# A change to a kernel

A Trainium2 kernel in raw Bass. Each change is traced through the code before it is run; then its result is given, and at the end why.

## The inputs

From the reference program:

~~~python
D_MODEL = 1024
BATCH = 1
SEQ = 1024
DEPTH = 2
CHUNK = 64
HEAD_DIM = 64
N_HEADS_A = 8
N_HEADS_B = 8
N_HEADS_C = 16
N_KV_HEADS_C = 2
LEFT_CHUNKS_A = 8
REL_CLIP = 256
Q_BLOCK = 128
WINDOW_C = 128
WINDOW_CHUNKS_C = WINDOW_C // CHUNK
ROPE_THETA = 10000.0
NORM_EPS = 1e-6
NEG_INF = -1e30
W_A = N_HEADS_A * HEAD_DIM
W_B = N_HEADS_B * HEAD_DIM
W_QC = N_HEADS_C * HEAD_DIM
W_KVC = N_KV_HEADS_C * HEAD_DIM
D_IN_AB = 3 * W_A + 3 * W_B + N_HEADS_B + (W_A + W_B)
D_IN_C = W_QC + 2 * W_KVC + W_QC
kernel_name = "hybrid_chunked_relbias_fox_swa_sink_encoder"
_drawn_inputs = setup_inputs
def setup_inputs(seed: int = 0) -> dict:
    key = jax.random.key(seed)
    ks = jax.random.split(key, 12)
    f32 = jnp.float32
    x = jax.random.normal(ks[0], (BATCH, SEQ, D_MODEL), f32)
    norm_0 = 1.0 + 0.05 * jax.random.normal(ks[1], (D_MODEL,), f32)
    w_in_0 = jax.random.normal(ks[2], (D_MODEL, D_IN_AB), f32) * D_MODEL ** -0.5
    rel_bias_0 = 0.1 * jax.random.normal(ks[3], (N_HEADS_A, 2 * REL_CLIP + 1), f32)
    f_bias_0 = 2.0 + 0.5 * jax.random.normal(ks[4], (N_HEADS_B,), f32)
    w_out_0 = jax.random.normal(ks[5], (W_A + W_B, D_MODEL), f32) * (W_A + W_B) ** -0.5
    norm_1 = 1.0 + 0.05 * jax.random.normal(ks[6], (D_MODEL,), f32)
    w_in_1 = jax.random.normal(ks[7], (D_MODEL, D_IN_C), f32) * D_MODEL ** -0.5
    sinks_1 = 0.5 * jax.random.normal(ks[8], (N_HEADS_C,), f32)
    w_out_1 = jax.random.normal(ks[9], (W_QC, D_MODEL), f32) * W_QC ** -0.5
    norm_f = 1.0 + 0.05 * jax.random.normal(ks[10], (D_MODEL,), f32)
    return {"x": x, "norm_0": norm_0, "w_in_0": w_in_0, "rel_bias_0": rel_bias_0,
            "f_bias_0": f_bias_0, "w_out_0": w_out_0, "norm_1": norm_1,
            "w_in_1": w_in_1, "sinks_1": sinks_1, "w_out_1": w_out_1, "norm_f": norm_f}
def setup_inputs(seed=0):
    import zlib
    import numpy as np
    out = dict(_drawn_inputs(seed))
    spreads = {}
    factors = {'norm_0': 3.143, 'rel_bias_0': 8.0, 'norm_1': 6.322, 'sinks_1': 8.0}
    for name, (base, spread) in spreads.items():
        noise = np.random.default_rng([zlib.crc32(name.encode()), seed]).standard_normal(out[name].shape)
        drawn = base * np.exp(spread * noise) if base else spread * noise
        out[name] = __import__('jax').numpy.asarray(drawn.astype(out[name].dtype))
    for name, factor in factors.items():
        out[name] = (out[name] * factor).astype(out[name].dtype)
    return out
~~~

## The kernel

This version passes the check below. Parts that the changes do not touch are left out, as marked.

~~~python
from contextlib import ExitStack
import concourse.bass as bass
from concourse import mybir
F32 = mybir.dt.float32
F32R = mybir.dt.float32r
ALU = mybir.AluOpType
ACT = mybir.ActivationFunctionType
P = 128
HD = 64
SEQ = 1024
DM = 1024
NT = SEQ // P
NK = DM // P
HALF = SEQ // 2
HEADS = 16
PAIRS = HEADS // 2
# ... lines 17 to 25 left out
HI, LO = 0, 1
TERMS = ((HI, HI), (HI, LO), (LO, HI))
# ... lines 28 to 39 left out
def ended_group(slot):
    if slot in (2, 4, 6, 8):
        return slot // 2 - 1
    return 4 + slot - 9 if slot >= 9 else None
def build_trunk(nc, x, norm_0, w_in_0, rel_bias_0, f_bias_0, w_out_0, norm_1, w_in_1, sinks_1,
                w_out_1, norm_f, c_ident, c_causal, c_window, c_rope, out):
# ... lines 46 to 49 left out
    y_dram = nc.dram_tensor("y_gated", (2, SEQ, DM), F32, kind="Internal").ap()
    x1_dram = nc.dram_tensor("x_mid", (SEQ, DM), F32, kind="Internal").ap()
    ctx = ExitStack()
    with ctx:
# ... lines 54 to 58 left out
        def at(name, shape, dt, offset):
            return nc.alloc_sbuf_tensor_at(name, shape, dt, offset=offset)
# ... lines 61 to 68 left out
        hT0 = at("hT0", [P, 2, NK, SEQ], F32R, R0)
        Wo0 = at("Wo0", [P, 2, NK, DM], F32R, R0)
# ... lines 71 to 73 left out
        SG1 = [at(f"SG1_{b}", [P, NT, P], F32, R0 + 40960 + 4096 * b) for b in range(2)]
        ROPE = at("ROPE", [P, NT, 2, HD], F32, R0 + 49152)
        R1 = R0 + 65536
        xt0 = at("xt0", [P, NT, DM], F32, R1)
        QZ0 = [at(f"QZ0_{b}", [P, 2, SEQ], F32R, R1 + 8192 * b) for b in range(2)]
        KX0 = [at(f"KX0_{b}", [P, 2, 2, SEQ], F32R, R1 + 16384 + 16384 * b) for b in range(2)]
        V0 = [at(f"V0_{b}", [P, NT, 2, P], F32R, R1 + 49152 + 8192 * b) for b in range(2)]
        SG0 = [at(f"SG0_{b}", [P, NT, P], F32, R1 + 65536 + 4096 * b) for b in range(2)]
        hT1 = at("hT1", [P, 2, NK, SEQ], F32R, R1)
        Wo1 = at("Wo1", [P, 2, NK, DM], F32R, R1)
        R2 = R1 + 73728
        Wslot = [at(f"W_{b}", [P, 2, NK, 2 * P], F32R, R2 + 16384 * b) for b in range(2)]
        WoRaw = at("WoRaw", [P, NK, DM], F32, R2)
        yT = [at(f"yT_{b}", [P, 2, NK, P], F32R, R2 + 16384 + 8192 * b) for b in range(2)]
# ... lines 88 to 96 stand in the diff
        HN = at("HN", [P, 2, DM], F32, R5)
        X1 = at("X1", [P, 2, DM], F32, R5)
        R6 = R5 + 8192
        BIAS = at("BIAS", [P, 2, SEQ], F32, R6)
        GB = at("GB", [P, DM], F32, R6)
        HN1 = at("HN1", [P, 2, DM], F32, R6)
        fz = at("fz", [8, SEQ], F32, R4)
        fe = at("fe", [8, SEQ], F32, R4 + 4096)
        fa = at("fa", [8, SEQ], F32, R5)
        fl = at("fl", [8, SEQ], F32, R5 + 4096)
        Wf = at("Wf", [P, NK, 8], F32, R6 + 4096)
        WfR = at("WfR", [P, 2, NK, 8], F32R, R6 + 4096 + 512)
        extrow = at("extrow", [8, EXT], F32, R6 + 4096 + 1024)
        fb = at("fb", [8, 1], F32, R6 + 4096 + 1024 + 4 * EXT)
        R7 = R6 + 8192
        Y = at("Y", [P, NT, P], F32, R7)
        GB1 = at("GB1", [P, DM], F32, R7)
# ... lines 114 to 145 left out
        S = [bank(f"S{i}") for i in range(3)]
# ... lines 147 to 168 left out
        s_raw = sem("raw_weights_loaded")
        s_wh = sem("weights_hi_written")
        s_w = sem("weights_split")
        s_gb = sem("norm_weights_loaded")
# ... lines 173 to 183 left out
        s_proj = sem("projection_group_done")
# ... lines 185 to 197 left out
        s_y = sem("y_written")
        s_ysum = sem("pv_halves_added")
        s_yst = [sem(f"y_tile_stored{i}") for i in range(NT)]
        s_qt = sem("rotated_transposed")
        s_qhi = sem("rotated_hi_written")
        s_qlo = sem("rotated_lo_written")
        s_nsk = sem("sinks_of_pair_ready")
        s_wor = [sem(f"raw_out_weights{i}") for i in range(4)]
        s_wohi = [sem(f"out_weights_hi{k}") for k in range(NK)]
        s_wolo = [sem(f"out_weights_lo{k}") for k in range(NK)]
        s_qr = sem("rope_products")
        s_rope = sem("rotated_ready")
        s_yt = [sem(f"y_tile_loaded{b}") for b in range(2)]
        s_xr = [sem(f"x_tile_loaded{b}") for b in range(2)]
        s_x1st = sem("x1_stored")
        s_mm = sem("out_projection_done")
        s_x1 = sem("x1_ready")
        def load_w(sp, n, blocks):
# ... lines 216 to 229 stand in the diff
        def blocks_of(n):
            if n < 2 * PAIRS:
                p = column_pair(n // 2)
                o = P * p if p < PAIRS_A else 3 * W_A + P * (p - PAIRS_A)
                if n % 2 == 0:
                    return [cols(w_in_0, o), cols(w_in_0, o + W_A)]
                return [cols(w_in_0, o + 2 * W_A), cols(w_in_0, GATE0 + P * p)]
            if n == 2 * PAIRS:
                return [cols(w_in_1, KC), cols(w_in_1, VC)]
            p = column_pair(n - 2 * PAIRS - 1)
            return [cols(w_in_1, P * p), cols(w_in_1, GATE1 + P * p)]
        BLK1 = 2 * PAIRS
        GRP1 = 12 * PAIRS
        CH1 = CHUNKS * PAIRS
        ST1 = 2 * NT * PAIRS
        PER = NK * len(TERMS)
# ... lines 246 to 249 left out
        pe, act, dve, pool, sp = nc.tensor, nc.scalar, nc.vector, nc.gpsimd, nc.sync
# ... lines 251 to 261 left out
        def pe_group0(g, base, blocks, m0, m1):
            for m in range(m0, m1):
                k, (a, b) = m // len(TERMS), TERMS[m % len(TERMS)]
                if m == 0:
                    if g in (0, 4):
                        pe.wait_ge(s_w, blocks + g // 4)
                    wait(pe, s_j, base + g - 1)
                if g < 4:
                    which, half = g % 2, g // 2
                    mm = nc.tensor.matmul(J[g % 2][:], Wslot[0][:, a, k, P * which:P * which + P],
                                          hT0[:, b, k, HALF * half:HALF * half + HALF],
                                          start=(m == 0), stop=(m == PER - 1))
                else:
                    t = g - 4
                    mm = nc.tensor.matmul(J[g % 2][:, 0:2 * P], hT0[:, a, k, P * t:P * t + P],
                                          Wslot[1][:, b, k, :], start=(m == 0), stop=(m == PER - 1))
                if m == PER - 1:
                    mm.then_inc(s_proj, 1)
        def act_group0(g, base, b):
            act.wait_ge(s_proj, base + g + 1)
            if g < 4:
                which, half = g % 2, g // 2
                tok = slice(HALF * half, HALF * half + HALF)
                for h in range(2):
# ... lines 286 to 289 left out
                    else:
                        ins = nc.scalar.activation(KX0[b][own, HI, h, tok], J[g % 2][own, :], ACT.Copy)
                ins.then_inc(s_jhi, 1)
            else:
                nc.scalar.activation(V0[b][:, g - 4, HI, :], J[g % 2][:, 0:P], ACT.Copy, scale=0.5)
                nc.scalar.activation(SG0[b][:, g - 4, :], J[g % 2][:, P:2 * P], ACT.Tanh, scale=0.5)\
                    .then_inc(s_jhi, 1)
        def dve_group0(g, base, b):
            dve.wait_ge(s_jhi, base + g + 1)
            if g < 4:
                which, half = g % 2, g // 2
                tok = slice(HALF * half, HALF * half + HALF)
                for h in range(2):
# ... lines 303 to 308 left out
                    else:
                        ins = nc.vector.tensor_tensor(KX0[b][own, LO, h, tok], J[g % 2][own, :],
                                                      KX0[b][own, HI, h, tok].bitcast(F32), ALU.subtract)
                ins.then_inc(s_j, 1)
            else:
                t = g - 4
                nc.vector.scalar_tensor_tensor(V0[b][:, t, LO, :], J[g % 2][:, 0:P], 0.5,
                                               V0[b][:, t, HI, :].bitcast(F32), ALU.mult, ALU.subtract)
# ... lines 317 to 325 left out
        def sp_bias(q):
            n, h = q // 2, q % 2
            if n % 2 == 0:
                wait(sp, s_bias, n + h)
                sp.dma_start(HK[:], bass.AP(ext_dram.tensor, EXT * (n + h) + CLIP + 1 - P,
                                            [[1, P], [1, 384]])).then_inc(s_hk, 16)
            else:
                wait(sp, s_sdone, CHUNKS // 2 * (q - 1))
                sp.dma_start(BIAS[:, h, :], bass.AP(cum_dram.tensor, SEQ * (n - 1 + h),
# ... lines 335 to 351 left out
        with nc.Block() as block:
# ... lines 353 to 370 left out
            def _(_pool):
# ... lines 372 to 377 left out
                nc.gpsimd.tensor_copy(WfR[:, HI], Wf[:]).then_inc(s_wf, 1)
                pool.wait_ge(s_wf, 1)
                nc.gpsimd.tensor_tensor(WfR[:, LO], Wf[:], WfR[:, HI].bitcast(F32),
# ... lines 381 to 386 left out
            def _(_act):
                act.dma_start(ident[:], c_ident).then_inc(s_const, 16)
                act.dma_start(trif, c_causal).then_inc(s_const, 16)
                act.dma_start(GB[:], bass.AP(norm_0.tensor, norm_0.offset, [[0, P], [1, DM]]))\
# ... lines 391 to 394 left out
                act.dma_start(relc[:], bass.AP(rel_bias_0.tensor, rel_bias_0.offset + 2 * CLIP,
# ... lines 396 to 398 left out
                act.dma_start(sinkc[:], bass.AP(sinks_1.tensor, sinks_1.offset, [[0, P], [1, HEADS]]))\
# ... lines 400 to 409 left out
                def hi(i):
                    for c in range(2):
                        act.wait_ge(s_ht, 2 * i + c + 1)
                        nc.scalar.activation(hT0[:, HI, 4 * c:4 * c + 4, P * i:P * i + P],
# ... lines 414 to 437 left out
            def _(_dve):
                dve.wait_ge(s_const, 48)
                def chain(n):
                    a = slice(TB * n, TB * n + TB)
                    dve.wait_ge(s_square, TB * n + TB)
                    nc.vector.tensor_scalar(var[:, a], ss[:, a], 1.0 / DM, EPS, ALU.mult, ALU.add)\
# ... lines 444 to 450 left out
                def lo(i):
                    for c in range(2):
                        dve.wait_ge(s_hthi, 2 * i + c + 1)
                        nc.vector.tensor_tensor(hT0[:, LO, 4 * c:4 * c + 4, P * i:P * i + P],
                                                T[c][:].rearrange("p (k t) -> p k t", k=4),
                                                hT0[:, HI, 4 * c:4 * c + 4, P * i:P * i + P].bitcast(F32),
# ... lines 457 to 515 left out
        def step_back(n, b, slot, lag, first):
            if slot >= lag:
                return (n, b, slot - lag) if slot - lag < 2 * NT else None
            return None if first else (n - 1, 1 - b, 2 * NT + slot - lag)
        def pe_window0(n, b, first, last):
            def scores(n, b, s):
# ... lines 522 to 526 left out
                for e, (j0, nj) in enumerate(STEPS[kind][s]):
# ... lines 528 to 532 left out
                    for hl in range(2):
                        mm = nc.tensor.matmul(o, q, KX0[b][:, hl, h, P * (k0 + j0):P * (k0 + j0 + nj)],
                                              start=(hl == HI), stop=(hl == LO and not diagonal))
# ... lines 536 to 549 left out
            def times_v(n, b, s):
# ... lines 551 to 554 left out
                for e, (j0, nj) in enumerate(STEPS[kind][s]):
                    c = chunk0(kind, s) + e
                    pe.wait_ge(s_lo, CHUNKS * n + c + 1)
                    for t in range(nj):
                        for pa in range(2):
                            mm = nc.tensor.matmul(PV[:, 0:P], PT[c % 2][:, pa, P * t:P * t + P],
                                                  V0[b][:, k0 + j0 + t, :, HD * h:HD * h + HD],
                                                  start=(j0 + t == 0 and pa == HI),
                                                  stop=(j0 + t == nk - 1 and pa == LO))
                    mm.then_inc(s_pv, 1)
            def project(slot, part):
                if last:
                    return
                if slot < NT:
                    m0 = PER // 4 * (2 * (slot % 2) + part)
                    pe_group0(slot // 2, 12 * (n + 1), 2 * (n + 1) + 1, m0, m0 + PER // 4)
                else:
                    m0 = PER // 2 * part
                    pe_group0(4 + slot - NT, 12 * (n + 1), 2 * (n + 1) + 1, m0, m0 + PER // 2)
            for slot in range(2 * NT + (2 if last else 0)):
                if slot < 2 * NT:
                    scores(n, b, slot)
                    project(slot, 0)
                step = step_back(n, b, slot, 2, first)
                if step:
                    times_v(*step)
                step = step_back(n, b, slot, 1, first)
                if step:
                    transposes(*step)
                if slot < 2 * NT:
                    project(slot, 1)
        def act_window0(n, b, first, last):
# ... lines 587 to 593 left out
            def hi(n, b, s):
                kind = KIND[b]
                for e, (j0, nj) in enumerate(STEPS[kind][s]):
                    c = chunk0(kind, s) + e
                    act.wait_ge(s_tr, CHUNKS * n + c + 1)
                    wait(act, s_pv, CHUNKS * n + c - 1)
                    nc.scalar.activation(PT[c % 2][:, HI, 0:P * nj], T[c % 2][:, 0:P * nj],
                                         ACT.Copy).then_inc(s_hi, 1)
            for slot in range(2 * NT + (2 if last else 0)):
                if slot == 0 and not first:
                    act_group0(11, 12 * n, b)
                if not last and ended_group(slot) is not None:
                    act_group0(ended_group(slot), 12 * (n + 1), 1 - b)
                step = step_back(n, b, slot, 1, first)
                if step and last:
                    hi(*step)
                if slot < 2 * NT:
# ... lines 611 to 618 stand in the diff
        def dve_window0(n, b, first, last):
            def rows(n, b, s):
                kind, h, i = KIND[b], s // NT, s % NT
                nk = key_tiles(kind, i)[1]
                if i == 0:
                    if kind == "A":
                        dve.wait_ge(s_bias, n + h + 1)
                    else:
                        dve.wait_ge(s_ck[h], 8 * n + 8)
                before = chunk0(kind, s - 1) if s >= 2 else \
                    chunk0(KIND[1 - b], 2 * NT + s - 1) - CHUNKS
                wait(dve, s_tr, CHUNKS * n + before)
                b0 = EXT - P * nk if kind == "A" else 0
                for e, (j0, nj) in enumerate(STEPS[kind][s]):
# ... lines 633 to 643 left out
            def lo(n, b, s):
# ... lines 645 to 647 left out
                for e, (j0, nj) in enumerate(STEPS[kind][s]):
                    c = chunk0(kind, s) + e
                    dve.wait_ge(s_hi, CHUNKS * n + c + 1)
                    nc.vector.tensor_tensor(PT[c % 2][:, LO, 0:P * nj], T[c % 2][:, 0:P * nj],
                                            PT[c % 2][:, HI, 0:P * nj].bitcast(F32),
                                            ALU.subtract).then_inc(s_lo, 1)
            def gated(n, b, s):
                kind, h, i = KIND[b], s // NT, s % NT
                st = 2 * NT * n + s
                dve.wait_ge(s_pv, CHUNKS * n + chunk0(kind, s + 1))
                nc.vector.tensor_reduce(ysum[:, 0:HD], PV[:, 0:P].rearrange("p (x d) -> p d x", x=2),
                                        mybir.AxisListType.X, ALU.add).then_inc(s_ysum, 1)
                if h == 0:
                    wait(dve, s_yst[i], 16 * n)
                dve.wait_ge(s_rinv, st + 1)
                dve.wait_ge(s_ysum, st + 1)
                nc.vector.scalar_tensor_tensor(Y[:, i, HD * h:HD * h + HD], ysum[:, 0:HD],
# ... lines 665 to 676 stand in the diff
                    dve_group0(ended_group(slot), 12 * (n + 1), 1 - b)
# ... lines 678 to 687 stand in the diff
        def dve_wo(Wo, k, layer):
            dve.wait_ge(s_wohi[k], layer + 1)
            nc.vector.tensor_tensor(Wo[:, LO, k, :], WoRaw[:, k, :], Wo[:, HI, k, :].bitcast(F32),
                                    ALU.subtract).then_inc(s_wolo[k], 1)
        def pool_wo(Wo, k, layer):
            pool.wait_ge(s_wor[k // 2], 16 * (layer + 1))
            nc.gpsimd.tensor_copy(Wo[:, HI, k, :], WoRaw[:, k, :]).then_inc(s_wohi[k], 1)
            pool.wait_ge(s_wohi[k], layer + 1)
            nc.gpsimd.tensor_tensor(Wo[:, LO, k, :], WoRaw[:, k, :], Wo[:, HI, k, :].bitcast(F32),
                                    ALU.subtract).then_inc(s_wolo[k], 1)
        def sp_wo(w_out, q):
            sp.dma_start(WoRaw[:, 2 * q:2 * q + 2, :],
                         w_out[2 * P * q:2 * P * q + 2 * P, :].rearrange("(k p) n -> p k n", p=P))\
                .then_inc(s_wor[q], 16)
        def rounds(eng, window):
            window(0, 0, True, False)
            window(1, 1, False, False)
            with eng.Fori(1, PAIRS // 2 - 1) as a:
                window(2 * a, 0, False, False)
                window(2 * a + 1, 1, False, False)
            window(PAIRS - 2, 0, False, False)
            window(PAIRS - 1, 1, False, True)
        with nc.Block() as block:
# ... lines 711 to 715 left out
                rounds(act, act_window0)
            @block.vector
            def _(_dve):
                rounds(dve, dve_window0)
            @block.sync
            def _(_sp):
                sp_bias(1)
                for n in range(PAIRS):
                    p = column_pair(n)
                    if 2 * n + 4 < 2 * PAIRS:
                        load_w(sp, 2 * n + 4, blocks_of(2 * n + 4))
                    if n + 1 < PAIRS:
                        sp_bias(2 * n + 2)
# ... lines 729 to 746 stand in the diff
                split_w(pool, 3, 12)
                for n in range(PAIRS):
                    if n % 2 == 1 and n + 1 < PAIRS:
                        pool_bias(2 * n + 2)
                    if 2 * n + 4 < 2 * PAIRS:
                        split_w(pool, 2 * n + 4, 12 * (n + 1) + 4)
                    if n % 2 == 1 and n + 1 < PAIRS:
                        pool_bias(2 * n + 3)
# ... lines 755 to 761 stand in the diff
            last = layer == 1
            with nc.Block() as block:
                @block.tensor
                def _(_pe):
                    def y_transposes(i):
                        pe.wait_ge(s_yt[i % 2], 16 * (4 * layer + i // 2 + 1))
                        for c in range(2):
                            if i >= 1:
                                pe.wait_ge(s_ytlo, b16 + 2 * i - 1 + c)
                            for k in range(4):
                                mm = nc.tensor.transpose(T[c][:, P * k:P * k + P],
                                                         YT[:, i % 2, P * (4 * c + k):P * (4 * c + k) + P],
                                                         ident[:])
                            mm.then_inc(s_ytr, 1)
                    def product(i, c):
# ... lines 777 to 780 left out
                        for k in range(NK):
                            if i == 0 and c == 0:
                                pe.wait_ge(s_wolo[k], layer + 1)
                            for n, (a, b) in enumerate(TERMS):
                                mm = nc.tensor.matmul(J[c][:], yT[i % 2][:, a, k, :],
                                                      Wo[:, b, k, HALF * c:HALF * c + HALF],
                                                      start=(k == 0 and n == 0),
                                                      stop=(k == NK - 1 and n == 2))
# ... lines 789 to 793 left out
                                pe.wait_ge(s_htlo, 16 + 2 * i - 1 + c)
                            for k in range(4):
                                mm = nc.tensor.transpose(S[c][:, P * k:P * k + P],
                                                         HN1[:, i % 2, P * (4 * c + k):P * (4 * c + k) + P],
                                                         ident[:])
                            mm.then_inc(s_ht, 1)
                    for j in range(NT + 2):
                        if j < NT:
                            y_transposes(j)
                        if 1 <= j <= NT:
                            product(j - 1, 0)
                            product(j - 1, 1)
                        if j >= 2 and not last:
# ... lines 807 to 814 stand in the diff
                                act.wait_ge(s_mm, b16 + 2 * j - 2)
                            for c in range(2):
                                act.wait_ge(s_ytr, b16 + 2 * j + c + 1)
                                nc.scalar.activation(yT[j % 2][:, HI, 4 * c:4 * c + 4, :],
                                                     T[c][:].rearrange("p (k t) -> p k t", k=4),
                                                     ACT.Copy).then_inc(s_ythi, 1)
                        if j >= 2 and not last:
                            i = j - 2
                            for c in range(2):
                                act.wait_ge(s_ht, 16 + 2 * i + c + 1)
                                nc.scalar.activation(hT1[:, HI, 4 * c:4 * c + 4, P * i:P * i + P],
                                                     S[c][:].rearrange("p (k t) -> p k t", k=4),
                                                     ACT.Copy).then_inc(s_hthi, 1)
                        if 1 <= j <= NT:
                            i = j - 1
                            act.wait_ge(s_jo, b16 + 2 * i + 2)
                            if not last:
                                act.dma_start(x1_dram[P * i:P * i + P, :], X1[:, i % 2, :])\
                                    .then_inc(s_st[i % 2], 16)
                            if i >= 2 and last:
                                act.wait_ge(s_ot[i % 2], 16 * (i // 2))
                            nc.scalar.activation(HN1[:, i % 2, :], X1[:, i % 2, :], ACT.Square,
                                                 accum_out=ss[:, i:i + 1]).then_inc(s_square, 1)
                            act.wait_ge(s_var, BATCHES + b8 + i + 1)
                            nc.scalar.activation(sd[:, i:i + 1], var[:, i:i + 1], ACT.Sqrt)\
# ... lines 840 to 846 stand in the diff
                                dve.wait_ge(s_ythi, b16 + 2 * j + c + 1)
                                nc.vector.tensor_tensor(yT[j % 2][:, LO, 4 * c:4 * c + 4, :],
                                                        T[c][:].rearrange("p (k t) -> p k t", k=4),
                                                        yT[j % 2][:, HI, 4 * c:4 * c + 4, :].bitcast(F32),
                                                        ALU.subtract).then_inc(s_ytlo, 1)
                        if j >= 2 and not last:
                            i = j - 2
                            for c in range(2):
                                dve.wait_ge(s_hthi, 16 + 2 * i + c + 1)
                                nc.vector.tensor_tensor(hT1[:, LO, 4 * c:4 * c + 4, P * i:P * i + P],
                                                        S[c][:].rearrange("p (k t) -> p k t", k=4),
                                                        hT1[:, HI, 4 * c:4 * c + 4, P * i:P * i + P]
                                                        .bitcast(F32), ALU.subtract).then_inc(s_htlo, 1)
                        if 1 <= j <= NT:
                            i = j - 1
                            dve.wait_ge(s_xr[i % 2], 16 * (4 * layer + i // 2 + 1))
                            if i >= 2 and not last:
                                dve.wait_ge(s_st[i % 2], 16 * (i // 2))
                            for c in range(2):
                                dve.wait_ge(s_mm, b16 + 2 * i + c + 1)
                                nc.vector.tensor_tensor(X1[:, i % 2, HALF * c:HALF * c + HALF], J[c][:],
                                                        XR[:, i % 2, HALF * c:HALF * c + HALF],
                                                        ALU.add).then_inc(s_jo, 1)
                            dve.wait_ge(s_square, 8 + b8 + i + 1)
                            nc.vector.tensor_scalar(var[:, i:i + 1], ss[:, i:i + 1], 1.0 / DM, EPS,
# ... lines 872 to 877 stand in the diff
                                                           rstd[:, i:i + 1], GB1[:], ALU.mult,
                                                           ALU.mult).then_inc(s_hn, 1)
                @block.sync
                def _(_sp):
# ... lines 882 to 895 stand in the diff
                        loads(i)
                    for b in range(2):
                        sp.wait_ge(s_ot[b] if last else s_st[b], 16 * 4)
                @block.gpsimd
                def _(_pool):
                    if not last:
                        split_w(pool, BLK1, GRP1)
                    for i in range(NT if last else 0):
                        pool.wait_ge(s_hn, 16 + i + 1)
                        pool.dma_start(out[P * i:P * i + P, :], HN1[:, i % 2, :]).then_inc(s_ot[i % 2], 16)
        out_phase(0, Wo0, norm_1, x)
        LEAD = 4
        def pe_group1(m, wslot, tile, part):
            for r in range(PER // 2 * part, PER // 2 * (part + 1)):
                k, (a, b) = r // len(TERMS), TERMS[r % len(TERMS)]
                if r == 0:
                    pe.wait_ge(s_j, GRP1 + m - 1)
                mm = nc.tensor.matmul(J[tile % 2][:, 0:2 * P], hT1[:, a, k, P * tile:P * tile + P],
                                      Wslot[wslot][:, b, k, :], start=(r == 0), stop=(r == PER - 1))
                if r == PER - 1:
                    mm.then_inc(s_proj, 1)
# ... lines 917 to 920 left out
        def act_group1(m, tile, b):
            act.wait_ge(s_proj, GRP1 + m + 1)
            if b is None:
                nc.scalar.activation(V1[:, tile, HI, :], J[tile % 2][:, P:2 * P], ACT.Copy, scale=0.5)\
# ... lines 925 to 928 left out
        def act_rotated(m, tile, b):
            act.wait_ge(s_qt, m + 1)
            tok = slice(P * tile, P * tile + P)
            for h in range(2):
                own = slice(HD * h, HD * h + HD)
                if b is None:
                    ins = nc.scalar.activation(KX1[own, HI, h, tok], T[1][own, 0:P], ACT.Copy)
# ... lines 936 to 939 left out
        def dve_group1(m, tile, b):
            dve.wait_ge(s_jhi, GRP1 + m + 1)
# ... lines 942 to 954 left out
            if b is None:
                nc.vector.scalar_tensor_tensor(V1[:, tile, LO, :], J[tile % 2][:, P:2 * P], 0.5,
                                               V1[:, tile, HI, :].bitcast(F32),
# ... lines 958 to 964 left out
        def dve_rotated(m, tile, b):
            dve.wait_ge(s_qhi, m + 1)
            tok = slice(P * tile, P * tile + P)
            for h in range(2):
                own = slice(HD * h, HD * h + HD)
                other = slice(HD - HD * h, P - HD * h)
                if b is None:
                    ins = nc.vector.tensor_tensor(KX1[own, LO, h, tok], T[1][own, 0:P],
                                                  KX1[own, HI, h, tok].bitcast(F32), ALU.subtract)
# ... lines 974 to 978 left out
        LEADIN = NT + LEAD
        def group_of(n, b, s, ago, last):
            q = s + LEAD - ago
            if last and q >= NT:
# ... lines 983 to 986 left out
        def back1(n, b, s, lag, first):
            if s >= lag:
                return (n, b, s - lag) if s - lag < NT else None
            return None if first else (n - 1, 1 - b, NT + s - lag)
        def pe_window1(n, b, first, last):
            def scores(n, b, s):
# ... lines 993 to 995 left out
                for h in range(2):
                    for hl in range(2):
                        mm = nc.tensor.matmul(S[s % 2][:, 2 * P * h:2 * P * h + P * nk],
                                              QZ1[b][:, h, P * s:P * s + P],
                                              KX1[:, hl, b, P * k0:P * (k0 + nk)],
                                              start=(hl == HI), stop=(hl == LO))
# ... lines 1002 to 1013 left out
            def times_v(n, b, s):
# ... lines 1015 to 1017 left out
                for h in range(2):
                    for t in range(nk):
                        for pa in range(2):
                            mm = nc.tensor.matmul(PV[:, P * h:P * h + P],
                                                  PT[s % 2][:, pa, P * (nk * h + t):P * (nk * h + t) + P],
                                                  V1[:, k0 + t, :, HD * b:HD * b + HD],
                                                  start=(t == 0 and pa == HI), stop=(t == nk - 1 and pa == LO))
                mm.then_inc(s_pv, 1)
            for s in range(NT + (2 if last else 0)):
                group = group_of(n, b, s, 0, last)
                if s < NT:
                    scores(n, b, s)
                if group:
                    m, tile, buf = group
                    if tile == 0:
                        pe.wait_ge(s_w, BLK1 + 2 + n + s // LEAD)
                    pe_group1(m, 1 - buf, tile, 0)
                step = back1(n, b, s, 1, first)
                if step:
                    transposes(*step)
                if group:
                    pe_group1(m, 1 - buf, tile, 1)
                step = back1(n, b, s, 2, first)
                if step:
                    times_v(*step)
                group = group_of(n, b, s, 1, last)
                if group:
                    pe_rotated(group[0], group[1])
        def act_window1(n, b, first, last):
# ... lines 1047 to 1054 left out
            def hi(n, b, s):
# ... lines 1056 to 1058 left out
                nc.scalar.activation(PT[s % 2][:, HI, 0:2 * P * nk], T[0][:, 0:2 * P * nk],
                                     ACT.Copy).then_inc(s_hi, 1)
            for s in range(NT + (2 if last else 0)):
                group = group_of(n, b, s, 1, last)
                if group:
                    act_group1(*group)
                group = group_of(n, b, s, 2, last)
# ... lines 1066 to 1069 left out
                step = back1(n, b, s, 1, first)
                if step:
                    hi(*step)
        def dve_window1(n, b, first, last):
            def rows(n, b, s):
                nk = key_tiles("C", s)[1]
                if s == 0:
                    p = n + 7 * b
                    nc.vector.tensor_scalar(nsink[:, b, :], sinkc[:, bass.ds(p, 2)], -1.0, None, ALU.mult)\
# ... lines 1079 to 1094 left out
            def lo(n, b, s):
# ... lines 1096 to 1100 left out
                nc.vector.tensor_tensor(PT[s % 2][:, LO, 0:2 * P * nk], T[0][:, 0:2 * P * nk],
                                        PT[s % 2][:, HI, 0:2 * P * nk].bitcast(F32),
# ... lines 1103 to 1105 left out
            def gated(n, b, s):
                st = ST1 + NT * n + s
                dve.wait_ge(s_pv, CH1 + NT * n + s + 1)
                nc.vector.tensor_reduce(ysum[:].rearrange("p (h d) -> p h d", h=2),
                                        PV[:, 0:2 * P].rearrange("p (h x d) -> p h d x", h=2, x=2),
                                        mybir.AxisListType.X, ALU.add).then_inc(s_ysum, 1)
                dve.wait_ge(s_yst[s], 16 * (PAIRS + n))
                dve.wait_ge(s_rinv, st + 1)
                dve.wait_ge(s_ysum, st + 1)
                for h in range(2):
                    ins = nc.vector.scalar_tensor_tensor(Y[:, s, HD * h:HD * h + HD],
                                                         ysum[:, HD * h:HD * h + HD],
                                                         rinv[:, s % 4, h:h + 1],
                                                         SG1[b][:, s, HD * h:HD * h + HD],
                                                         ALU.mult, ALU.mult)
                ins.then_inc(s_y, 1)
            for s in range(NT + (3 if last else 0)):
                group = group_of(n, b, s, 1, last)
# ... lines 1124 to 1127 left out
                group = group_of(n, b, s, 2, last)
                if group:
                    dve_rotated(*group)
                step = back1(n, b, s, 3, first)
                if step:
                    gated(*step)
                step = back1(n, b, s, 1, first)
                if step:
                    lo(*step)
        with nc.Block() as block:
            @block.tensor
            def _(_pe):
                pe.wait_ge(s_w, BLK1 + 1)
                for v in range(LEADIN):
                    if v == NT:
                        pe.wait_ge(s_w, BLK1 + 2)
                    for part in range(2):
                        pe_group1(v, v // NT, v % NT, part)
                    if v >= 1:
                        pe_rotated(v - 1, (v - 1) % NT)
                pe.wait_ge(s_kdup, 32 * PAIRS + 32)
                rounds(pe, pe_window1)
            @block.scalar
            def _(_act):
                act.dma_start(ROPE[:], c_rope.rearrange("(t p) c d -> p t c d", p=P)).then_inc(s_rope_c, 16)
                act.dma_start(WM, c_window).then_inc(s_rope_c, 16)
                for v in range(LEADIN):
                    if v >= 1:
                        act_group1(*lead_group(v - 1))
                    if v >= 2:
# ... lines 1158 to 1164 stand in the diff
                dve.wait_ge(s_rope_c, 32)
                for v in range(LEADIN):
                    if v >= 1:
                        dve_group1(*lead_group(v - 1))
# ... lines 1169 to 1175 stand in the diff
                load_w(sp, BLK1 + 1, blocks_of(BLK1 + 1))
                load_w(sp, BLK1 + 2, blocks_of(BLK1 + 2))
                sp.wait_ge(s_qlo, NT)
                sp.dma_start(KX1[HD:P, :, 0, :].bitcast(F32), KX1[0:HD, :, 0, :].bitcast(F32))\
                    .then_inc(s_kdup, 16)
                sp.dma_start(KX1[0:HD, :, 1, :].bitcast(F32), KX1[HD:P, :, 1, :].bitcast(F32))\
                    .then_inc(s_kdup, 16)
                for n in range(PAIRS):
                    p = column_pair(n)
                    if n + 2 < PAIRS:
# ... lines 1186 to 1205 stand in the diff
        "w_out_1", "norm_f"]
def constants(np):
    causal = np.where(np.arange(P)[None, :] > np.arange(P)[:, None], BIG, 0.0).astype(np.float32)
    window = np.zeros((P, 2 * P), np.float32)
    window[:HD, :HD] = BIG
    window[:HD, 3 * HD:] = BIG
    window[HD:, :2 * HD] = BIG
    half = HD // 2
    inv = np.float32(10000.0) ** (-np.arange(half, dtype=np.float32) / np.float32(half))
    ang = np.arange(SEQ, dtype=np.float32)[:, None] * inv[None, :]
    cos, sin = np.cos(ang), np.sin(ang)
    rope = np.stack([np.concatenate([cos, cos], 1), np.concatenate([-sin, sin], 1)], 1).astype(np.float32)
    return {"c_ident": np.eye(P, dtype=np.float32), "c_causal": causal, "c_window": window, "c_rope": rope}
def kernel(**inputs):
# ... lines 1220 to 1229 left out
    out = nc.dram_tensor("out", (1, SEQ, DM), F32, kind="ExternalOutput").ap()
# ... lines 1231 to 1233 left out
~~~

## The check

Each version is built for the chip and then run in the instruction-level simulator with its race detector on. The run must end, and the outputs must be finite and agree with the reference within bounds. A version can fail by a data race, a semaphore race, a deadlock, NaN or inf, wrong values, a read of memory that it has not written, or a refusal by the build. The simulator fills memory that was never written with NaN and refuses most reads of bytes that still belong to an earlier tile.

## Change 1, to the kernel above

~~~diff
--- before.py
+++ after.py
@@ -88,9 +88,10 @@
         XR = at("XR", [P, 2, DM], F32, R1 + 65536)
         R3 = R2 + 32768
         raw = at("raw", [P, NK, 2 * P], F32, R3)
+        YT = at("YT", [P, 2, DM], F32, R3)
         R4 = R3 + 8192
         L = at("L", [P, 2, SEQ], F32, R4)
-        YT = at("YT", [P, 2, DM], F32, R4)
+        raw_kv = at("raw_kv", [P, NK, 2 * P], F32, R4)
         junk = at("junk", [P, DM], F32, R4)
         R5 = R4 + 8192
         PT = [at(f"PT_{b}", [P, 2, 512], F32R, R5 + 4096 * b) for b in range(2)]
@@ -216,14 +217,16 @@
             if n >= 1:
                 sp.wait_ge(s_w, n)
             for b, src in enumerate(blocks):
-                sp.dma_start(raw[:, :, P * b:P * b + P], src).then_inc(s_raw, 16)
+                stage = raw_kv if n == BLK1 else raw
+                sp.dma_start(stage[:, :, P * b:P * b + P], src).then_inc(s_raw, 16)
         def split_w(pool, n, need):
             pool.wait_ge(s_raw, 32 * (n + 1))
             if need is not None:
                 pool.wait_ge(s_proj, need)
-            nc.gpsimd.tensor_copy(Wslot[n % 2][:, HI], raw[:]).then_inc(s_wh, 1)
+            stage = raw_kv if n == BLK1 else raw
+            nc.gpsimd.tensor_copy(Wslot[n % 2][:, HI], stage[:]).then_inc(s_wh, 1)
             pool.wait_ge(s_wh, n + 1)
-            nc.gpsimd.tensor_tensor(Wslot[n % 2][:, LO], raw[:], Wslot[n % 2][:, HI].bitcast(F32),
+            nc.gpsimd.tensor_tensor(Wslot[n % 2][:, LO], stage[:], Wslot[n % 2][:, HI].bitcast(F32),
                                     ALU.subtract).then_inc(s_w, 1)
         def cols(w, c):
             return w[:, c:c + P].rearrange("(k p) c -> p k c", p=P)
@@ -611,8 +614,8 @@
                     exps(n, b, slot)
                 if step and not last:
                     hi(*step)
-                if last and slot % 3 == 2 and slot // 3 < len(WO_WINDOW):
-                    act_wo(Wo0, WO_WINDOW[slot // 3], 0)
+                if last and 0 <= slot - WO0_SLOT < len(WO0_OTHERS):
+                    act_wo(Wo0, WO0_OTHERS[slot - WO0_SLOT], 0)
         def dve_holds_wait(n):
             if not isinstance(n, int):
                 nc.vector.memset(held[:], 0.0)
@@ -665,12 +668,15 @@
                                                rinv[:, s % 4, 0:1],
                                                SG0[b][:, i, HD * h:HD * h + HD],
                                                ALU.mult, ALU.mult).then_inc(s_y, 1)
-            for slot in range(2 * NT + (3 if last else 0)):
+            for slot in range(2 * NT + (2 if last else 0)):
                 step = step_back(n, b, slot, 3, first)
-                if step:
+                if step and (slot == 0 or not last):
                     gated(*step)
                 if slot < 2 * NT:
                     rows(n, b, slot)
+                step = step_back(n, b, slot, 2, first)
+                if step and last:
+                    gated(*step)
                 if slot == 0 and not first:
                     dve_group0(11, 12 * n, b)
                 if not last and ended_group(slot) is not None:
@@ -678,10 +684,14 @@
                 step = step_back(n, b, slot, 1, first)
                 if step:
                     lo(*step)
-                if last and slot % 3 == 2 and slot // 3 < len(WO_WINDOW):
-                    dve_wo(Wo0, WO_WINDOW[slot // 3], 0)
-        WO_POOL = (0, 2, 4, 6)
-        WO_WINDOW = (1, 3, 5, 7)
+                if last and 0 <= slot - WO0_SLOT - 1 < len(WO0_OTHERS):
+                    dve_wo(Wo0, WO0_OTHERS[slot - WO0_SLOT - 1], 0)
+        def load_y(layer, i):
+            sp.wait_ge(s_yst[i], 16 * PAIRS * (layer + 1))
+            sp.dma_start(YT[:, i % 2, :], y_dram[layer, P * i:P * i + P, :]).then_inc(s_yt[i % 2], 16)
+        WO0_POOL, WO0_OTHERS = (0, 1, 2, 3, 4), (5, 6, 7)
+        WO1_POOL, WO1_OTHERS = (4, 5), (6, 7, 0, 1, 2, 3)
+        WO0_SLOT = NT
         def act_wo(Wo, k, layer):
             act.wait_ge(s_wor[k // 2], 16 * (layer + 1))
             nc.scalar.activation(Wo[:, HI, k, :], WoRaw[:, k, :], ACT.Copy).then_inc(s_wohi[k], 1)
@@ -729,18 +739,23 @@
                         sp_dup0(n + 1)
                     if 2 * n + 5 < 2 * PAIRS:
                         load_w(sp, 2 * n + 5, blocks_of(2 * n + 5))
+                    if n == PAIRS - 2:
+                        sp.wait_ge(s_proj, GRP1 - 8)
+                        sp_wo(w_out_0, 0)
+                        sp_wo(w_out_0, 1)
                     if n == PAIRS - 1:
                         sp.wait_ge(s_proj, GRP1)
-                        for q in range(4):
-                            sp_wo(w_out_0, q)
+                        sp_wo(w_out_0, 2)
+                        sp_wo(w_out_0, 3)
+                        sp.wait_ge(s_w, BLK1)
                     for i in range(NT):
+                        if n == PAIRS - 1 and i in (3, 4):
+                            load_y(0, i - 3)
                         sp.wait_ge(s_y, 2 * NT * n + NT + i + 1)
                         sp.dma_start(y_dram[0, P * i:P * i + P, P * p:P * p + P], Y[:, i, :])\
                             .then_inc(s_yst[i], 16)
                     if n + 1 < PAIRS:
                         sp_bias(2 * n + 3)
-                for i in range(NT):
-                    sp.wait_ge(s_yst[i], 16 * PAIRS)
             @block.gpsimd
             def _(_pool):
                 pool_bias(1)
@@ -755,7 +770,7 @@
                     if 2 * n + 5 < 2 * PAIRS:
                         split_w(pool, 2 * n + 5, 12 * (n + 1) + 12)
                 pool.wait_ge(s_proj, GRP1)
-                for k in WO_POOL:
+                for k in WO0_POOL:
                     pool_wo(Wo0, k, 0)
         def out_phase(layer, Wo, w_norm, residual):
             b16, b8 = 16 * layer, 8 * layer
@@ -807,8 +822,6 @@
                             h_transposes(j - 2)
                 @block.scalar
                 def _(_act):
-                    act.dma_start(GB1[:], bass.AP(w_norm.tensor, w_norm.offset, [[0, P], [1, DM]]))\
-                        .then_inc(s_gb, 16)
                     for j in range(NT + 2):
                         if j < NT:
                             if j >= 2:
@@ -840,7 +853,6 @@
                                 .then_inc(s_sqrt, 1)
                 @block.vector
                 def _(_dve):
-                    dve.wait_ge(s_gb, 16 * (layer + 1))
                     for j in range(NT + 2):
                         if j < NT:
                             for c in range(2):
@@ -872,6 +884,8 @@
                                                     ALU.mult, ALU.add).then_inc(s_var, 1)
                             dve.wait_ge(s_sqrt, BATCHES + b8 + i + 1)
                             rsqrt_chain(slice(i, i + 1), BATCHES + b8 + i)
+                            if i == 0:
+                                dve.wait_ge(s_gb, 16 * (layer + 1))
                             if i >= 2 and not last:
                                 dve.wait_ge(s_ht, 16 + 2 * i - 2)
                             nc.vector.scalar_tensor_tensor(HN1[:, i % 2, :], X1[:, i % 2, :],
@@ -882,14 +896,16 @@
                     def loads(i):
                         if i >= 2:
                             sp.wait_ge(s_ytr, b16 + 2 * i - 2)
-                        sp.dma_start(YT[:, i % 2, :], y_dram[layer, P * i:P * i + P, :])\
-                            .then_inc(s_yt[i % 2], 16)
-                        if i >= 2:
+                            load_y(layer, i)
                             sp.wait_ge(s_jo, b16 + 2 * i - 2)
                         sp.dma_start(XR[:, i % 2, :], residual[P * i:P * i + P, :])\
                             .then_inc(s_xr[i % 2], 16)
                     loads(0)
                     loads(1)
+                    for i in range(NT):
+                        sp.wait_ge(s_yst[i], 16 * PAIRS * (layer + 1))
+                    sp.dma_start(GB1[:], bass.AP(w_norm.tensor, w_norm.offset, [[0, P], [1, DM]]))\
+                        .then_inc(s_gb, 16)
                     if not last:
                         load_w(sp, BLK1, blocks_of(BLK1))
                     for i in range(2, NT):
@@ -1158,7 +1174,7 @@
                         act_rotated(*lead_group(v - 2))
                 rounds(act, act_window1)
                 act.wait_ge(s_proj, GRP1 + NT * (PAIRS + 1))
-                for k in WO_WINDOW:
+                for k in WO1_OTHERS:
                     act_wo(Wo1, k, 1)
             @block.vector
             def _(_dve):
@@ -1169,7 +1185,7 @@
                     if v >= 2:
                         dve_rotated(*lead_group(v - 2))
                 rounds(dve, dve_window1)
-                for k in WO_WINDOW:
+                for k in WO1_OTHERS:
                     dve_wo(Wo1, k, 1)
             @block.sync
             def _(_sp):
@@ -1186,20 +1202,25 @@
                         load_w(sp, BLK1 + 3 + n, blocks_of(BLK1 + 3 + n))
                     if n == PAIRS - 1:
                         sp.wait_ge(s_proj, GRP1 + NT * (PAIRS + 1))
-                        for q in range(4):
-                            sp_wo(w_out_1, q)
+                        sp_wo(w_out_1, 0)
+                        sp_wo(w_out_1, 1)
+                        sp.wait_ge(s_w, BLK1 + 1 + PAIRS)
                     for i in range(NT):
+                        if n == PAIRS - 1 and i in (3, 4):
+                            load_y(1, i - 3)
+                        if n == PAIRS - 2 and i == LEAD:
+                            sp.wait_ge(s_proj, GRP1 + NT * PAIRS)
+                            sp_wo(w_out_1, 2)
+                            sp_wo(w_out_1, 3)
                         sp.wait_ge(s_y, ST1 + NT * n + i + 1)
                         sp.dma_start(y_dram[1, P * i:P * i + P, P * p:P * p + P], Y[:, i, :])\
                             .then_inc(s_yst[i], 16)
-                for i in range(NT):
-                    sp.wait_ge(s_yst[i], 2 * 16 * PAIRS)
             @block.gpsimd
             def _(_pool):
                 for n in range(PAIRS):
                     split_w(pool, BLK1 + 1 + n, GRP1 + NT * n)
                 pool.wait_ge(s_proj, GRP1 + NT * (PAIRS + 1))
-                for k in WO_POOL:
+                for k in WO1_POOL:
                     pool_wo(Wo1, k, 1)
         out_phase(1, Wo1, norm_f, x1_dram)
 _INS = ["x", "norm_0", "w_in_0", "rel_bias_0", "f_bias_0", "w_out_0", "norm_1", "w_in_1", "sinks_1",
~~~

### Trace

1. Hunks in order.
   - YT moves from R4 to R3, onto `raw`. New `raw_kv` sits at R4, on L and `junk`.
   - `load_w` and `split_w` use `raw_kv` when n == BLK1 = 16.
   - In the last window of layer 0, ACT converts WO0_OTHERS at slots 8 to 10.
   - `dve_window0`: the last window runs 18 slots with `gated` at lag 2, and `dve_wo` at slots 9 to 11.
   - New `load_y` and new k lists.
   - SP layer 0: out-weights 0,1 load at n=6, and 2,3 at n=7. YT loads are issued among the stores, and the trailing s_yst waits are removed.
   - Pool list is 0 to 4.
   - `out_phase`: the GB1 load moves from ACT to SP after the s_yst waits. The DVE s_gb wait moves to i == 0. `loads` drops YT for i < 2.
   - Layer 1: new lists. Out-weights 2,3 load at n=6, i=4, and 0,1 at n=7. YT loads are early, and the trailing waits are removed.

2. Sizes. `raw_kv` is 8*256*4 = 8192 bytes, exactly R4 to R5. YT is 2*1024*4 = 8192 bytes, exactly R3 to R4. No total grows. BLK1, WO0_SLOT and `load_y` are bound in the enclosing function before any call that reaches them.

3. Does the early YT load overwrite `raw` while Pool reads it? In layer 0, SP runs `sp.wait_ge(s_w, BLK1)`, value 16, before its stores of n=7. `split_w` increments s_w once, on its second read of `stage`, after waiting on s_wh from the first. Blocks 0 to 15 give exactly 16, so both reads of block 15 are complete. In layer 1 the value is 16+1+8 = 25, and the last block is BLK1+3+5 = 24, the 25th split. Both are reachable and exact.

4. Does block 16 meet YT? It goes to `raw_kv` at R4 during `out_phase(0)`, while YT lives at R3. L was last read in the preceding Block, and the Square in this phase writes HN1, not `junk`. Pool reads `raw_kv` after s_raw 32*17, under the same name that SP wrote. Block 17 returns to `raw` at R3 in the next Block; PE's YT transposes lie in the earlier one.

5. Out-weights 0,1 of layer 0. WoRaw k 0 to 3 fill R2 to R2+16384, which is Wslot[0]. SP waits `s_proj, GRP1 - 8` = 88. Pair 7 starts at group 84, and only g < 4 reads Wslot[0], that is 84 to 87. At 88 those are done. Block 14 is the last split into that slot before `out_phase`.
   - Can the wait stall? Group 87 ends in window 6 slot 7. SP's stores of n=6 need s_y 105 and up, from h=1, which come later. Window 6 needs only stores of n=5, issued earlier.
   - Parts 2,3 cover Wslot[1] and wait for 96, the end of pair 7's groups 4 to 11. That closes the slot.

6. Is Wo0 written over hT0 too early? Pool waits for s_proj 96. ACT's k = 5,6,7 use s_wor[2] and s_wor[3], whose DMAs SP issues only after 96. The order carries through the semaphore. The lists 0-4 and 5-7 cover each k once, so s_wohi and s_wolo each reach 1. In `out_phase(0)`, `split_w` of block 16 writes Wslot[0], holding k 0 to 3, all read by Pool in the previous Block. yT lies over k 4 to 7, also finished by then.

7. The lag change, by hand, n=7.
   - Slot 0: lag 3 gives gated(6,13); after rows(7,0), lag 2 gives gated(6,14).
   - Slot 1: gated(6,15). Slot 2: gated(7,0). Slot 9: gated(7,7). Slot 17: gated(7,15). None is lost or repeated, so s_y still ends at 128.

8. Does the tighter lag form a cycle? At slot t, PE issues scores(t), then times_v(t-2), then transposes(t-1). DVE does rows(t), gated(t-2), lo(t-1). gated(t-2) needs times_v(t-2), which needs lo(t-2) from DVE slot t-1, and the PV bank freed by gated(t-3), also slot t-1. rows(t) needs transposes through step t-2, in PE slot t-1. Each arrow points backwards. At slot 0, times_v(6,14) needs gated(6,13), which stands before rows. PE's PV wait is in unprinted lines 551-554; an earlier `gated` only meets such a wait sooner. The rinv write is unprinted too; gated waits `s_rinv, st + 1`. If it lies in rows or lo of that step, it precedes.

9. Can ACT at slot 8 wait for ever on s_wor[2]? SP reaches it after the n=6 stores, whose last s_y is gated(6,15) at slot 1, and sp_bias(15), which needs s_sdone only through window 6. Neither depends on ACT slot 8. DVE slot 9 waits on ACT slot 8, which is earlier work.

10. y_dram. `load_y(0, 0)` at i=3 waits `s_yst[0]` for 128. That includes n=7's store of tile 0, issued three trips before. `load_y(0, 1)` at i=4 waits on s_yst[1] likewise. Tiles 2 to 7 wait inside `load_y` in the next phase. Layer 1 asks for 256, the sum of both layers. The DMA page of the Trainium skill warns that with two DMAs in flight on one semaphore, a wait for the first one's count can pass before that DMA has fully landed; here `gated` waits for the earlier store of a tile before h=0 of the next pair, so each s_yst has one outstanding. Each s_yt load follows the transposes of tile i-2, which waited on the former load.

11. GB1 lies on Y at R7. With the trailing waits removed, Y stores may be in flight when `out_phase` begins. SP now waits every s_yst[i] at 128 (256) before the GB1 DMA, which closes it. DVE's first GB1 read is after `dve.wait_ge(s_gb, 16 * (layer + 1))` at i=0. SP reaches that DMA without needing DVE, since loads(0) and loads(1) have no waits.

12. Layer 1 out-weights. Block 17+p goes to slot (17+p)%2, so pair 6 is last in Wslot[1] and pair 7 (block 24) uses Wslot[0]. Pair 6's groups are 96+8+48 = 152 to 159. SP waits for 96+64 = 160 before parts 2,3, which fill Wslot[1]. With LEAD 4, pair 6 ends at window 6 slot 3; SP stands at i=4 of n=6, so no stall. Parts 0,1 wait for 168, the end of pair 7, in window 7 slot 3; PE needs no n=7 store for that. The lists (4,5) and (6,7,0,1,2,3) cover eight k. ACT and Pool wait for 168 before writing Wo1 over hT1, and DVE follows s_wohi at 2.

13. Weighing. The riskiest new access is the early YT load onto `raw` inside the attention Block; `sp.wait_ge(s_w, BLK1)` and its layer 1 counterpart close it. The GB1 load over Y is next, closed by the s_yst loop. What remains is unprinted waits around PV and rinv under the shorter lag. The forecast is that the version passes.

Verdict before the run: it passes the check (chance of passing: 87 in 100).

### Result

The version passed the check.

## Why change 1 passed

A near version failed with a data race:

~~~text
RaceCondition: Single-core race (core 0)
WRITE(GB1_96) without proper synchronization with prior op READ(Y_95) that updates y_tile_stored2 to 128, but this WRITE only waited on y_tile_stored2 >= 112. Both are SDMA packets (numbered per (queue, engine) ring, over the whole run, in the order their producers registered them): prior is packets on HWDGE queue of SP (qSPDynamicHW) engines 0,1,2,3,4,5,6,7,8,9,10,11,12,13,14,15 (#136 on engine 0); current is packets on HWDGE queue of Activation (qActDynamicHW) engines 0,1,2,3,4,5,6,7,8,9,10,11,12,13,14,15 (#8 on engine 0): different DMA queues, and nothing but a waited semaphore orders packe [cut]
[cut]
~~~

From that version to this one:

~~~diff
--- before.py
+++ after.py
@@ -823,6 +823,4 @@
                 @block.scalar
                 def _(_act):
-                    act.dma_start(GB1[:], bass.AP(w_norm.tensor, w_norm.offset, [[0, P], [1, DM]]))\
-                        .then_inc(s_gb, 16)
                     for j in range(NT + 2):
                         if j < NT:
@@ -856,5 +854,4 @@
                 @block.vector
                 def _(_dve):
-                    dve.wait_ge(s_gb, 16 * (layer + 1))
                     for j in range(NT + 2):
                         if j < NT:
@@ -888,4 +885,6 @@
                             dve.wait_ge(s_sqrt, BATCHES + b8 + i + 1)
                             rsqrt_chain(slice(i, i + 1), BATCHES + b8 + i)
+                            if i == 0:
+                                dve.wait_ge(s_gb, 16 * (layer + 1))
                             if i >= 2 and not last:
                                 dve.wait_ge(s_ht, 16 + 2 * i - 2)
@@ -904,4 +903,8 @@
                     loads(0)
                     loads(1)
+                    for i in range(NT):
+                        sp.wait_ge(s_yst[i], 16 * PAIRS * (layer + 1))
+                    sp.dma_start(GB1[:], bass.AP(w_norm.tensor, w_norm.offset, [[0, P], [1, DM]]))\
+                        .then_inc(s_gb, 16)
                     if not last:
                         load_w(sp, BLK1, blocks_of(BLK1))
~~~

The riskiest overlap is `GB1` on `Y`: both are allocated at `R7`. Change 1 removes the trailing `s_yst` waits from both attention Blocks, so the last stores that read `Y` can still be in flight when `out_phase` starts. In the kernel before the change, that trailing loop made SP wait for 128 (256 in layer 1) before the Block ended. That protected the `GB1` load on ACT.

The near version issued that load on ACT with no `s_yst` wait. Its message names `GB1_96` written on ACT's queue against `Y_95` read on SP's. The store takes `y_tile_stored2` to 128, but the write is only behind 112. That is 16*7, what `wait(dve, s_yst[i], 16 * n)` asks at n = 7, the likely source of the ordering it had.

The passing version moves the load to SP, behind `sp.wait_ge(s_yst[i], 16 * PAIRS * (layer + 1))` for all eight tiles. DVE first reads `GB1` after `dve.wait_ge(s_gb, 16 * (layer + 1))` at i = 0.

The deciding rule is in the message (only a waited semaphore orders different DMA queues) and in the skill's DMA page, which makes the full completion count the ordering available. The simulator pass does not prove a chip run; not run there.

The trace in hindsight. The forecast was right. Step 11 decided it: it found the `GB1` over `Y` overlap, the removed waits and the replacing loop, which the near run confirms. Recounted and sound: `s_w` 16 and 25, `s_proj` 88, 96, 160 and 168, `s_y` 105 and 128, `s_yst` 128 and 256. Step 13 ranked the YT load over `raw` first; it is closed by `s_w`, but the overlap a run showed breaking was its second choice. Step 8 rested partly on left-out lines for the PV wait and the `rinv` write; the pass settles that no deadlock or race appeared there in the simulator.

To carry over. When a change deletes completion waits at the end of a Block, list every buffer those DMAs still read and check that each later write to the same bytes, on any queue, is still ordered after those reads (here, by waiting for the full count).
